# A change to a kernel

A Trainium2 kernel in Tile. Each change is traced through the code before it is run; then its result is given, and at the end why.

## The inputs

From the reference program:

~~~python
D_MODEL = 1024
BATCH = 1
SEQ = 256
DEPTH = 2
CHUNK = 64
EPS = 1e-6
ROPE_BASE = 10000.0
RET_HEADS = 4
RET_DK = 128
RET_DV = 128
RET_WIDTH = RET_HEADS * RET_DV
CONV_CH = 512
CONV_GROUPS = 8
CONV_K = 31
SG_CH = 512
SG_GROUPS = 4
SG_BLOCK = 128
SC_CH = 512
SC_GROUPS = 8
SC_K = 3
D_FF = 2816
N_EXPERTS = 8
TOP_K = 2
D_EXPERT = 3584
MOE_BLOCK = 256
EVEN_IN = 2 * RET_HEADS * RET_DK + 2 * RET_WIDTH + 2 * CONV_CH
ODD_IN = 2 * SG_CH + 3 * SC_CH
N_EVEN = (DEPTH + 1) // 2
N_ODD = DEPTH // 2
kernel_name = 'hybrid_retention_conformer_gmlp_shortconv_moe'
_first_inputs = setup_inputs
_narrow_inputs = setup_inputs
~~~

The reference program's inputs, by name, type and shape:

~~~text
x: float32 [1, 256, 1024]
e_norm_mix: float32 [1, 1024]
e_w_in: float32 [1, 1024, 3072]
e_ret_gn: float32 [1, 512]
e_dw_w: float32 [1, 31, 512]
e_dw_b: float32 [1, 512]
e_cv_ln_g: float32 [1, 512]
e_cv_ln_b: float32 [1, 512]
e_w_out: float32 [1, 1024, 1024]
e_norm_ffn: float32 [1, 1024]
e_ffn_gate: float32 [1, 1024, 2816]
e_ffn_up: float32 [1, 1024, 2816]
e_ffn_down: float32 [1, 2816, 1024]
o_norm_mix: float32 [1, 1024]
o_w_in: float32 [1, 1024, 2560]
o_sg_ln_g: float32 [1, 512]
o_sg_ln_b: float32 [1, 512]
o_sg_w: float32 [1, 4, 128, 128]
o_sg_b: float32 [1, 4, 128]
o_sc_w: float32 [1, 3, 512]
o_w_out: float32 [1, 1024, 1024]
o_norm_ffn: float32 [1, 1024]
o_router: float32 [1, 1024, 8]
o_exp_gate: float32 [1, 8, 1024, 3584]
o_exp_up: float32 [1, 8, 1024, 3584]
o_exp_down: float32 [1, 8, 3584, 1024]
final_norm: float32 [1024]
~~~

## The kernel

This version passes the check below. Parts that the changes do not touch are left out, as marked.

~~~python
from contextlib import ExitStack
import numpy as np
import concourse.bass as bass
import concourse.tile as tile
from concourse import mybir
from concourse.bass import ds
from concourse._compat import with_exitstack
F32 = mybir.dt.float32
F32R = mybir.dt.float32r
I32 = mybir.dt.int32
BF16 = mybir.dt.bfloat16
AF = mybir.ActivationFunctionType
OP = mybir.AluOpType
AX = mybir.AxisListType
PSUM = bass.MemoryType.PSUM
P = 128
T = 256
TB = 2
D = 1024
KB = D // P
EPS = 1e-6
CHUNK = 64
HEADS = 4
CH = 512
CB = CH // P
TAPS = 31
PAD = 32
SC_K = 3
FF = 2816
NE = 8
DE = 3584
CW = 512
N_RAW = 7
N_HI = 4
N_LO = 4
LEAD = 3
LOADS = 9
FIRST = 2
LOAD_A = 5
LOAD_B = 6
FINE = 4
WARM = (7, 4)
START_WARM = (12, 10)
CAPS = (64, 96, 96, 96, 96, 64, 64, 64)
ORDER = (0, 1, 2, 5, 3, 4, 6, 7)
STRIP = 32
PAIR = 256
CUTS = {(96, 2048): [e for b in range(3) for e in
# ... lines 49 to 57 left out
BANKS = {(96, 2048): (512, 512, 512), (96, 1536): (512, 512, 128), (64, 2048): (512, 512), (64, 1536): (512, 256)}
PLAIN = {(96, 1536): (3, 4)}
def plain(form, u):
    return u in PLAIN.get(form, ())
def hidden_at(form, u, k, g):
    c = PAIR * u + (128 * k if plain(form, u) else 0)
    for q, g_, c0, n, bank, o0 in CUTS[form]:
        if g_ == g and c0 <= c < c0 + n:
            o = o0 + c - c0
            return bank, o // 128 + (0 if plain(form, u) else k), q
    raise KeyError((form, u, k, g))
def turned_plain(form, bank, o):
    kinds = {plain(form, c // PAIR) for q, g, c0, n, b, o0 in CUTS[form] if b == bank
             for c in range(c0, c0 + n, 128) if o <= o0 + c - c0 < o + PAIR}
    assert len(kinds) == 1, (form, bank, o)
    return kinds.pop()
DOWN = {96: [(0, 0, 0, 0, 512, 0), (0, 1, 1, 0, 512, 0), (0, 2, 2, 0, 512, 0),
# ... lines 75 to 77 left out
PE_TAPS = 9
TAP_CUTS = (6, 4, 16, 13, 13, 11, 10)
SCR = {"even": 7, "ffn": 5, "late": 6}
def f32(ap):
    return ap.bitcast(F32)
class Weights:
    def __init__(self, nc, pool, units, whole):
        self.nc, self.pool, self.units, self.whole = nc, pool, units, whole
        self.raw, self.parts = {}, {}
        self.loaded = self.split = self.used = 0
        self.place, self.begun = {}, {}
    def _pieces(self, i):
        n = self.units[i][0][0]
        m = max(1, n // 2) if i < FIRST or i >= len(self.units) - FINE else n
        return [slice(k, k + m) for k in range(0, n, m)]
    def _load(self, i):
        shape, src = self.units[i]
        if i in self.place:
            raw = self.place.pop(i)()[:, :shape[0] * shape[1]].rearrange("p (k n) -> p k n", k=shape[0])
        else:
            raw = self.pool.tile([P] + shape, F32, name="raw", tag="raw", bufs=N_RAW)
# ... lines 99 to 107 left out
    def load_to(self, n):
        while self.loaded < min(n, len(self.units)):
            self._load(self.loaded)
            self.loaded += 1
    def split_to(self, n):
        while self.split < min(n, len(self.units)):
            self.split_one()
    def split_one(self):
        i = self.split
        self.split += 1
        self.load_to(i + 1)
        if i in self.whole:
            return
        if i not in self.begun:
            self.begin(i)
        for high, low in self.begun.pop(i):
            high()
            low()
    def begin(self, i):
        raw = self.raw.pop(i)
        shape = [P] + self.units[i][0]
        hi = self.pool.tile(shape, F32R, name="hi", tag="hi", bufs=N_HI)
        lo = self.pool.tile(shape, F32R, name="lo", tag="lo", bufs=N_LO)
        self.parts[i] = (hi, lo)
        def high(k):
            self.nc.scalar.copy(hi[:, k, :], raw[:, k, :])
        def low(k):
            self.nc.vector.tensor_tensor(lo[:, k, :], raw[:, k, :], f32(hi[:, k, :]), OP.subtract)
        self.begun[i] = [(lambda k=k: high(k), lambda k=k: low(k)) for k in self._pieces(i)]
        return self.begun[i]
    def high_ahead(self, i):
        for high, low in self.begin(i):
            high()
        self.begun[i] = [(lambda: None, low) for _, low in self.begun[i]]
    def take(self):
        i = self.used
        self.used += 1
        return self.raw.pop(i) if i in self.whole else self.parts.pop(i)
    def next(self):
        self.load_to(self.used + LOADS)
        self.split_to(self.used + LEAD)
        return self.take()
def three_products(nc, ps, xh, xl, wh, wl, ks, first, last):
    n = 0
    total = 3 * len(ks)
    for a, b in ks:
        for x in (xh, xl):
            nc.tensor.matmul(ps, x(a), wh(b), start=(first and n == 0), stop=(last and n == total - 1))
            n += 1
    for a, b in ks:
        nc.tensor.matmul(ps, xh(a), wl(b), start=False, stop=(last and n == total - 1))
        n += 1
def overflow(nc, pool, wpool, small, w_gate, w_up, w_down, e, rank, wgt, slot, hn, h, ident,
             ps_gu, ps_t, ps_acc, scr, n_chunks):
    rk = small.tile([P, TB, 1], F32, name="rk2")
    nc.vector.tensor_copy(rk, rank[:, :, ds(e, 1)])
    wg = small.tile([P, TB, 1], F32, name="wg2")
    nc.vector.tensor_copy(wg, wgt[:, :, ds(e, 1)])
    oh = pool.tile([P, TB, P], F32, name="oh2", tag="scr", bufs=SCR["late"])
    for tb in range(TB):
        nc.vector.tensor_scalar(oh[:, tb, :], slot, rk[:, tb, :], None, op0=OP.is_equal)
    xe = pool.tile([P, KB, P], F32, name="xe2", tag="y0")
    for half in range(2):
# ... lines 171 to 178 left out
    for tb in range(TB):
        nc.tensor.transpose(t[:, tb * P:(tb + 1) * P], oh[:, tb, :], ident)
    ot = pool.tile([P, T], F32, name="ot2", tag="swT")
    nc.scalar.copy(ot, t[:, :T])
    def weights(w, shape, **kw):
        raw = wpool.tile([P] + shape, F32, name="raw", tag="raw", bufs=N_RAW)
        nc.sync.dma_start(raw, w.rearrange("(k p) n -> p k n", p=P))
        return raw
    acc = [ps_acc(), ps_acc()]
    for c in range(n_chunks):
# ... lines 189 to 204 left out
        hT = pool.tile([P, 4, P], F32, name="hh2", tag=f"hid{c % 2}")
# ... lines 206 to 214 left out
    y = pool.tile([P, D], F32, name="y2", tag="y1")
    for half in range(2):
        nc.scalar.copy(y[:, half * CW:(half + 1) * CW], acc[half])
    for tb in range(TB):
        for half in range(2):
# ... lines 220 to 233 left out
):
    nc = tc.nc
    def row(ap1, n):
        return bass.AP(tensor=ap1.tensor, offset=ap1.offset, ap=[[0, P], [1, n]])
    def cols(w, k0, nk, c0, n):
        return w[k0 * P:(k0 + nk) * P, c0:c0 + n].rearrange("(k p) n -> p k n", p=P)
    units = []
    def add_cols(w, c0, n):
        if n > 256:
            units.append(([4, n], cols(w, 0, 4, c0, n)))
            units.append(([4, n], cols(w, 4, 4, c0, n)))
        else:
            units.append(([8, n], cols(w, 0, 8, c0, n)))
    def add_rows(w, k0, nk):
        for k in range(k0, k0 + nk, 2):
            units.append(([2, D], cols(w, k, 2, 0, D)))
    HC = CH // 2
# ... lines 251 to 253 left out
    EV = {"q": 0, "k": 1, "v": 2, "g": 3}
    OD = {"v": 1, "cg": 3, "hv": 4, "u": 0, "bg": 2}
# ... lines 256 to 267 left out
    NCH = DE // CW
    PARTS = [(0, 2048), (2048, DE - 2048)]
    steps = [(place, p) for place in ORDER for p in PARTS]
    regs = {}
    def of_expert(w, place, view):
        def src():
            return view(w[0] if place == 0 else w[ds(regs[place], 1)].rearrange("o k n -> (o k) n"))
        return src
    def add_expert(w, place, p):
        for k in range(KB):
            units.append(([1, p[1]], of_expert(w, place, lambda m, k=k: cols(m, k, 1, *p))))
    def add_down(place, p):
        for u in range(p[1] // PAIR):
            rows = slice(p[0] + u * PAIR, p[0] + (u + 1) * PAIR)
            order = "(k p) n -> p k n" if plain((CAPS[place], p[1]), u) else "(p k) n -> p k n"
            units.append(([2, D], of_expert(o_exp_down[0], place,
                                            lambda m, rows=rows, order=order: m[rows].rearrange(order, k=2))))
    first_unit = len(units)
    for i, (place, p) in enumerate(steps):
# ... lines 287 to 293 left out
    consts = ctx.enter_context(tc.tile_pool(name="consts", bufs=1))
    wpool = ctx.enter_context(tc.tile_pool(name="weights", bufs=1))
    psum = ctx.enter_context(tc.tile_pool(name="psum", bufs=1, space=PSUM))
    W = Weights(nc, wpool, units, whole)
    def ps_gu():
        return psum.tile([P, CW], F32, name="gu", tag="gu", bufs=4)
    def ps_t():
        return psum.tile([P, CW], F32, name="pt", tag="pt", bufs=2)
    def ps_acc():
        return psum.tile([P, CW], F32, name="acc", tag="acc", bufs=2)
    h = consts.tile([P, TB, D], F32, name="h")
    xr = x.rearrange("b (n p) d -> p (b n) d", p=P)
    ident = consts.tile([P, P], F32, name="ident")
    gains = [consts.tile([n * KB, P], F32, name=f"gains{n}") for n in (1, 3)]
    gT = consts.tile([P, 4 * KB], F32, name="gT")
    eps_t = consts.tile([P, 1], F32, name="eps_t")
    nc.vector.memset(eps_t, EPS)
    tri = consts.tile([P, 2, P], BF16, name="tri")
    nc.vector.memset(tri, 1.0)
    def keep_warm(n, t):
        ps = ps_gu()
        for _ in range(n):
            nc.tensor.matmul(ps[:, :2 * P], t[:, 0, :], t.rearrange("p a b -> p (a b)"), start=True, stop=True)
    def load_gain(g, to):
        nc.sync.dma_start(to, g[0].rearrange("(k p) -> k p", p=P))
    def turn_gains(i, c0):
        n = gains[i].shape[0]
        t = ps_t()
        nc.tensor.transpose(t[:, :n], gains[i], ident[:n, :n])
        nc.vector.tensor_copy(gT[:, c0:c0 + n], t[:, :n])
# ... lines 324 to 328 left out
    for tb, half in ((1, 0), (0, 1), (1, 1)):
        nc.sync.dma_start(h[:, tb, halves[half]], xr[:, tb, halves[half]])
    W.load_to(4)
    def load_row(pool, ap1, tag):
        t = pool.tile([P, D], F32, name="grow", tag=tag)
        nc.sync.dma_start(t, row(ap1, D))
        return t
    def rsqrt(dst, src, scale=1.0):
        nc.scalar.activation(dst, src, AF.Sqrt, bias=eps_t, scale=scale)
        nc.vector.reciprocal(dst, dst)
    def split(src, hi, lo):
        nc.scalar.copy(hi, src)
        nc.vector.tensor_tensor(lo, src, f32(hi), OP.subtract)
    small = ctx.enter_context(tc.tile_pool(name="small", bufs=1))
    def scr(pool, name):
        return pool.tile([P, CW], F32, name=name, tag="scr", bufs=SCR[pool.name])
    def blocks(t):
        return t.rearrange("p (k n) -> p k n", n=P)
    def tok(tb):
        return slice(tb * P, (tb + 1) * P)
    def transpose4(src, n=4):
        t = ps_t()
        for j in range(n):
            nc.tensor.transpose(t[:, j * P:(j + 1) * P], src[:, j * P:(j + 1) * P], ident)
        return t
    def transpose_split(src, hi, lo, k0, tb, n=4):
        tv = blocks(transpose4(src, n)[:, :n * P])
        split(tv, hi[:, k0:k0 + n, tok(tb)], lo[:, k0:k0 + n, tok(tb)])
    class Norm:
        def __init__(self, pool, which):
            self.pool, self.which = pool, which
            self.hi = consts.tile([P, KB, T], F32R, name="xh", tag="xh")
            self.lo = consts.tile([P, KB, T], F32R, name="xl", tag="xl")
            self.ss = small.tile([P, TB], F32, name="ss", tag="ss", bufs=2)
            self.rstd = small.tile([P, TB], F32, name="rstd", tag="rstd", bufs=2)
        def high(self, tb, half):
            k0 = half * 4
            t = transpose4(h[:, tb, half * CW:(half + 1) * CW])
            hg = blocks(scr(self.pool, "hg"))
            g = gT[:, self.which * KB + k0:self.which * KB + k0 + 4]
            nc.vector.tensor_tensor(hg, blocks(t), g[:, :, None].to_broadcast([P, 4, P]), OP.mult)
            s = (slice(None), slice(k0, k0 + 4), tok(tb))
            nc.scalar.copy(self.hi[s], hg)
            return lambda: nc.vector.tensor_tensor(self.lo[s], hg, f32(self.hi[s]), OP.subtract)
        def prep(self, tb):
            for low in [self.high(tb, half) for half in range(2)]:
                low()
        def stats(self, tb):
            sq_ = self.pool.tile([P, D], F32, name="sqscr", tag="hid1" if self.pool.name == "late" else "big")
            nc.scalar.activation(sq_, h[:, tb, :], AF.Square, accum_out=self.ss[:, tb:tb + 1])
        def finish(self):
            rsqrt(self.rstd, self.ss, 1.0 / D)
    def project(nm, n=CW, between=None, take=W.next, early=False):
        pss = [ps_gu(), ps_gu()]
        if n > 256:
# ... lines 384 to 388 left out
        for tb in range(TB):
# ... lines 390 to 399 left out
    def add_to_h(pss, tb):
        for half in range(2):
            c = slice(half * CW, (half + 1) * CW)
            nc.vector.tensor_tensor(h[:, tb, c], pss[half], h[:, tb, c], OP.add)
    def rows_product(yh, yl, nk, after):
        pss = [[ps_gu(), ps_gu()] for _ in range(TB)]
        nu = nk // 2
        def unit(u, w, tb):
            for half in range(2):
                c = slice(half * CW, (half + 1) * CW)
                three_products(nc, pss[tb][half], lambda k: yh[:, k, tok(tb)], lambda k: yl[:, k, tok(tb)],
                               lambda k: w[0][:, k, c], lambda k: w[1][:, k, c],
                               [(2 * u + k, k) for k in range(2)], u == 0, u == nu - 1)
# ... lines 413 to 417 left out
        for tb in range(TB):
# ... lines 419 to 422 left out
    with tc.tile_pool(name="even", bufs=1) as pool, tc.manual_schedule():
# ... lines 424 to 426 left out
        prm = pool.tile([P, 2, P], F32, name="prm")
# ... lines 428 to 431 left out
        rot = pool.tile([P, TB, 2, CHUNK], F32, name="rot")
        nc.sync.dma_start(rot, c_rot)
        W.load_to(N_RAW)
        decay = pool.tile([P, HEADS, 3 * P], F32, name="decay")
        mean_m = pool.tile([P, P], F32, name="mean_m")
        nc.vector.memset(mean_m, 1.0 / CH)
        cpad = pool.tile([P, CB, PAD + T], F32, name="cpad")
# ... lines 439 to 444 left out
        def start(tb, u, k):
            three_products(nc, pab[tb], lambda j: nm.hi[:, j, tok(tb)], lambda j: nm.lo[:, j, tok(tb)],
                           lambda j: w01[u][0][:, j, :], lambda j: w01[u][1][:, j, :],
                           [(4 * u + j, j) for j in (k, k + 1)], u == 0 and k == 0, u == 1 and k == 2)
# ... lines 449 to 458 left out
        for tb in range(TB):
# ... lines 460 to 476 left out
        for tb in range(TB):
            for k in (0, 2):
                start(tb, 1, k)
        def gated(ps, hc):
            for tb in range(TB):
                s_ = sig[tb][:, hc * HC:(hc + 1) * HC]
                nc.scalar.activation(s_, ps[tb][:, HC:], AF.Sigmoid, scale=rstd[:, tb:tb + 1])
                nc.vector.scalar_tensor_tensor(s_, ps[tb][:, :HC], rstd[:, tb:tb + 1], s_,
                                               op0=OP.mult, op1=OP.mult)
        def conv_in(hc):
            for tb in range(TB):
                t = transpose4(sig[tb][:, hc * HC:(hc + 1) * HC], 2)
                nc.scalar.copy(cpad[:, 2 * hc:2 * hc + 2, PAD + tb * P:PAD + (tb + 1) * P], blocks(t[:, :HC]))
# ... lines 490 to 496 left out
        pc = pool.tile([P, 2, P], F32, name="pc")
        def params():
            t = ps_t()
            nc.tensor.transpose(t[:, :TAPS * CB], prm[:TAPS * CB, 0, :], ident[:TAPS * CB, :TAPS * CB])
            nc.tensor.transpose(t[:, P:P + 4 * CB], prm[:4 * CB, 1, :], ident[:4 * CB, :4 * CB])
            nc.vector.tensor_copy(pc[:, 0, :TAPS * CB], t[:, :TAPS * CB])
            nc.vector.tensor_copy(pc[:, 1, :4 * CB], t[:, P:P + 4 * CB])
            conv_in(0)
            turn_gains(1, KB)
        pab = project(nm, take=W.take, between=params)
        conv = pool.tile([P, CB, T], F32, name="conv")
        def tap_in(b, j):
            return (cpad[:, b, PAD - (TAPS - 1) + j:PAD - (TAPS - 1) + j + T],
                    pc[:, 0, j * CB + b:j * CB + b + 1])
        todo = [(b, j) for b in range(CB) for j in range(PE_TAPS, TAPS)]
        def taps(n):
            for _ in range(min(n, len(todo))):
                b, j = todo.pop(0)
                src, wj = tap_in(b, j)
                if j == PE_TAPS:
                    nc.vector.tensor_scalar(conv[:, b, :], src, wj, pc[:, 1, b:b + 1],
                                            op0=OP.mult, op1=OP.add)
                else:
                    nc.vector.scalar_tensor_tensor(conv[:, b, :], src, wj, conv[:, b, :],
                                                   op0=OP.mult, op1=OP.add)
        pcv = [ps_acc(), ps_acc()]
        def diagonals(b):
            res = []
            for j in range(PE_TAPS):
                dg = pool.tile([P, P], F32, name="dg", tag="dg", bufs=PE_TAPS)
                nc.scalar.activation(dg, ident, AF.Copy, scale=pc[:, 0, j * CB + b:j * CB + b + 1])
                res.append(dg)
            return res
        def tensor_taps(b, dgs):
            for j in range(PE_TAPS):
                nc.tensor.matmul(pcv[b // 2][:, (b % 2) * T:(b % 2 + 1) * T], dgs[j], tap_in(b, j)[0],
                                 start=(j == 0), stop=(j == PE_TAPS - 1))
        def rotate(ps, tb):
            z = scr(pool, "z").rearrange("p (a b c) -> p a b c", a=HEADS, b=2)
            nc.scalar.activation(z.rearrange("p a b c -> p (a b c)"), ps[tb], AF.Copy, scale=rstd[:, tb:tb + 1])
            cos = rot[:, tb, 0:1, :].to_broadcast([P, 2, CHUNK])[:, None].to_broadcast([P, HEADS, 2, CHUNK])
            sin = rot[:, tb, 1:2, :].to_broadcast([P, HEADS, CHUNK])
            z1 = scr(pool, "z1").rearrange("p (a b c) -> p a b c", a=HEADS, b=2)
            z2 = scr(pool, "z2").rearrange("p (a b c) -> p a b c", a=HEADS, b=2)
            nc.vector.tensor_tensor(z1, z, cos, OP.mult)
            nc.vector.scalar_tensor_tensor(z2[:, :, 0, :], z[:, :, 1, :], -1.0, sin, op0=OP.mult, op1=OP.mult)
            nc.vector.tensor_tensor(z2[:, :, 1, :], z[:, :, 0, :], sin, OP.mult)
            nc.vector.tensor_tensor(z1, z1, z2, OP.add)
            return z1.rearrange("p a b c -> p (a b c)")
        def turned(z, dst, tb):
            nc.scalar.copy(dst[:, :, tok(tb)], blocks(transpose4(z)))
        qT = pool.tile([P, HEADS, T], F32, name="qT", tag="qT")
        kT = pool.tile([P, HEADS, T], F32, name="kT", tag="kT")
# ... lines 550 to 581 left out
        vv = pool.tile([P, TB, CH], F32, name="vv", tag="vv")
        for tb in range(TB):
# ... lines 584 to 591 left out
        def values():
            for tb in range(TB):
                pr.append(ps_t())
                for hd in range(HEADS):
                    c = slice(hd * P, (hd + 1) * P)
                    if tb == 0:
                        nc.tensor.matmul(pr[tb][:, c], decay[:, hd, :P], vv[:, 0, c], start=True, stop=True)
                    else:
                        nc.tensor.matmul(pr[tb][:, c], decay[:, hd, P:2 * P], vv[:, 0, c], start=True, stop=False)
                        nc.tensor.matmul(pr[tb][:, c], decay[:, hd, 2 * P:], vv[:, 1, c], start=False, stop=True)
# ... lines 602 to 604 left out
        st = pool.tile([P, TB, HEADS, 6], F32, name="st")
        mv = pool.tile([P, TB, HEADS, 2], F32, name="mv")
        rs = pool.tile([P, TB, HEADS], F32, name="rs")
        rn = [scr(pool, "rn") for _ in range(TB)]
        for tb in range(TB):
            for hd in range(HEADS):
                nc.vector.bn_stats(st[:, tb, hd, :], pr[tb][:, hd * P:(hd + 1) * P])
        for tb in range(TB):
# ... lines 613 to 617 left out
        nm_ = pool.tile([P, TB, HEADS], F32, name="nm_")
        nc.vector.scalar_tensor_tensor(nm_, mv[:, :, :, 0], -1.0, rs, op0=OP.mult, op1=OP.mult)
        for tb in range(TB):
# ... lines 621 to 626 left out
        for tb in range(TB):
            nc.scalar.activation(gg[tb], pg[tb], AF.Silu, scale=rstd[:, tb:tb + 1])
            nc.vector.tensor_tensor(rn[tb], rn[tb], gg[tb], OP.mult)
        yr = pool.tile([P, HEADS, T], F32, name="yr", tag="qT")
        for tb in range(TB):
# ... lines 632 to 641 left out
        def retained(tb, halves=(0, 1)):
            for half in halves:
                c = slice(half * CW, (half + 1) * CW)
                for k in range(4):
                    nc.tensor.matmul(pss[tb][half], yr[:, k, tok(tb)], wo[k // 2][:, k % 2, c],
                                     start=(k == 0), stop=False)
        def convolved(tb, half):
            c = slice(half * CW, (half + 1) * CW)
            for u, (wh, wl) in enumerate(wc):
                three_products(nc, pss[tb][half], lambda k: sh[:, k, tok(tb)], lambda k: sl[:, k, tok(tb)],
                               lambda k: wh[:, k, c], lambda k: wl[:, k, c],
                               [(2 * u + k, k) for k in range(2)], False, u == 1)
# ... lines 654 to 658 left out
        sq = pool.tile([P, CB, T], F32, name="sq", tag="big")
        sh = pool.tile([P, CB, T], F32R, name="sh", tag="kT")
        sl = pool.tile([P, CB, T], F32R, name="sl", tag="vv")
        cr = pool.tile([P, T], F32, name="cr")
        pm = ps_t()
        for tb in range(TB):
# ... lines 665 to 667 left out
        for tb in range(TB):
# ... lines 669 to 674 left out
        for tb in range(TB):
# ... lines 676 to 679 left out
        for tb in range(TB):
# ... lines 681 to 685 left out
        for tb in range(TB):
# ... lines 687 to 692 left out
        for half in range(2):
# ... lines 694 to 699 left out
        def between():
            nm.prep(1)
            W.load_to(W.used + 4)
            W.split_to(W.used + 2)
        pg = project(nm, between=between, take=W.take, early=True)
    with tc.tile_pool(name="ffn", bufs=1) as pool:
        nm.pool = pool
        for tb in range(TB):
# ... lines 708 to 710 left out
        fh = pool.tile([P, FF // P, T], F32R, name="fh")
        fl = pool.tile([P, FF // P, T], F32R, name="fl")
# ... lines 713 to 727 left out
    with tc.tile_pool(name="late", bufs=1) as pool:
        nm.pool = pool
        for tb in range(TB):
# ... lines 731 to 737 left out
        rw = consts.tile([P, KB, NE], F32, name="rw")
# ... lines 739 to 742 left out
        slot = consts.tile([P, P], F32, name="slot")
        nc.sync.dma_start(slot, c_slot)
        DW = NE * NE + NE
        pairs = pool.tile([NE, DW], F32, name="pairs")
        nc.sync.dma_start(pairs, c_pairs)
        thr = consts.tile([P, TB, NE, NE], F32, name="thr")
# ... lines 749 to 755 left out
        pc = pool.tile([P, CB * 4], F32, name="opc")
# ... lines 757 to 760 left out
        swT = pool.tile([P, CB, P], F32, name="swT", tag="swT")
        nc.vector.tensor_copy(swT, t.rearrange("p (k n) -> p k n", n=P))
        nc.vector.memset(swT[CHUNK:, :, :CHUNK], 0.0)
        yh = pool.tile([P, KB, T], F32R, name="oyh", tag="y0")
        yl = pool.tile([P, KB, T], F32R, name="oyl", tag="y1")
        OPAD = 4
        x1 = pool.tile([P, 2 * D], F32, name="spad", tag="x1")
        x2 = pool.tile([P, 2 * D], F32, name="vn", tag="x2")
        pv = project(nm)
        vn = x2[:, :D].rearrange("p (t c) -> p t c", t=TB)
        for tb in range(TB):
            nc.scalar.activation(vn[:, tb, :], pv[tb], AF.Gelu_apprx_tanh, scale=rstd[:, tb:tb + 1])
            st = pool.tile([P, 6], F32, name="ost", tag="ost", bufs=2)
            mv = pool.tile([P, 2], F32, name="omv", tag="omv", bufs=2)
            rs = pool.tile([P, 1], F32, name="ors", tag="ors", bufs=2)
# ... lines 776 to 783 left out
        for tb in range(TB):
# ... lines 785 to 790 left out
        for tb in range(TB):
# ... lines 792 to 807 left out
        for tb in range(TB):
# ... lines 809 to 820 left out
        for tb in range(TB):
# ... lines 822 to 826 left out
            nc.vector.tensor_tensor(y_, t.rearrange("p (k n) -> p k n", n=P), sconv[:, :, s], OP.mult)
            split(y_, yh[:, CB:, s], yl[:, CB:, s])
        hn = consts.tile([P, TB, D], F32, name="hn", tag="xh")
        pl = [ps_acc(), ps_acc()]
        rss = small.tile([P, TB], F32, name="rss")
        rrs = small.tile([P, TB], F32, name="rrs")
        lg = small.tile([P, TB, NE], F32, name="lg")
        ots = pool.tile([P, 2, T], F32R, name="ots", tag="swT")
        lgT = scr(pool, "lgT")[:NE, :T]
        def scale_half(hT, half):
            g = gT[:, 3 * KB + half * 4:3 * KB + half * 4 + 4]
            nc.vector.tensor_tensor(hT[0], hT[1], g[:, :, None].to_broadcast([P, 4, P]), OP.mult)
        def turn_half(tb, half, scale=True):
            t = transpose4(h[:, tb, half * CW:(half + 1) * CW])
            hT = (blocks(scr(pool, "hT")), blocks(t))
            if not scale:
                return hT
            scale_half(hT, half)
            return hT[0]
        def logits(tb, half, hT):
            for k in range(4):
                nc.tensor.matmul(pl[tb][:NE, :P], rw[:, half * 4 + k, :], hT[:, k, :],
                                 start=(half == 0 and k == 0), stop=(half == 1 and k == 3))
        def factor(tb):
            sq_ = pool.tile([P, D], F32, name="sqscr", tag="hid1")
            nc.scalar.activation(sq_, h[:, tb, :], AF.Square, accum_out=rss[:, tb:tb + 1])
            nc.scalar.activation(rrs[:, tb:tb + 1], rss[:, tb:tb + 1], AF.Sqrt, bias=eps_t, scale=1.0 / D)
        def normed(tb, halves=(0, 1)):
            if halves[0] == 0:
                nc.vector.reciprocal(rrs[:, tb:tb + 1], rrs[:, tb:tb + 1])
            for half in halves:
                s = slice(half * CW, (half + 1) * CW)
                nc.vector.scalar_tensor_tensor(hn[:, tb, s], h[:, tb, s], rrs[:, tb:tb + 1], grow[:, s],
                                               op0=OP.mult, op1=OP.mult)
        def rt(name, n=NE):
            return small.tile([P, TB, n], F32, name=name)
        def wide(t):
            return t.to_broadcast([P, TB, NE])
        def one_hot(place, of):
            oh = rooms["oh"]
            for tb in range(TB):
                nc.vector.tensor_scalar(oh[:, tb, :], slot, of[:, tb, place:place + 1], None, op0=OP.is_equal)
            ohs[place] = oh
        with tc.manual_schedule():
            ob = [[ps_gu(), ps_gu()] for _ in range(TB)]
            def out_group(u, w, tb, half):
                c = slice(half * CW, (half + 1) * CW)
                three_products(nc, ob[tb][half], lambda k: yh[:, k, tok(tb)], lambda k: yl[:, k, tok(tb)],
                               lambda k: w[0][:, k, c], lambda k: w[1][:, k, c],
                               [(2 * u + k, k) for k in range(2)], u == 0, u == KB // 2 - 1)
            def add_half(tb, half):
                c = slice(half * CW, (half + 1) * CW)
                nc.vector.tensor_tensor(h[:, tb, c], ob[tb][half], h[:, tb, c], OP.add)
            for u in range(KB // 2 - 2):
                w = W.next()
                for tb in range(TB):
                    for half in range(2):
                        out_group(u, w, tb, half)
            last = [(KB // 2 - 2 + i, W.next() if i == 0 else W.take()) for i in range(2)]
            W.split_to(W.used + 2)
            r2 = pool.tile([P, 2 * D], F32, name="rooms2", tag="x2")
            n = KB * max(CAPS)
            rooms = {"xe": [r2[:, i * n:(i + 1) * n].rearrange("p (k n) -> p k n", k=KB) for i in range(2)],
                     "oh": r2[:, 2 * n:2 * n + TB * P].rearrange("p (t n) -> p t n", t=TB)}
            homes = ([lambda: wpool.tile([P, 2 * D], F32, name="raw", tag="raw", bufs=N_RAW)] * N_RAW +
                     [lambda: pool.tile([P, 2 * D], F32, name="raw_x1", tag="x1")] +
                     [lambda: consts.tile([P, 2 * D], F32, name="raw_xl", tag="xl")] +
                     [lambda tag=tag: wpool.tile([P, 2 * D], F32, name="raw_" + tag, tag=tag, bufs=4)
                      for _ in range(4) for tag in ("hi", "lo")] +
                     [lambda tag=tag: pool.tile([P, 2 * D], F32, name="raw_" + tag, tag=tag) for tag in ("y0", "y1")])
# ... lines 897 to 934 left out
            diff = small.tile([P, TB, NE, NE], F32, name="diff")
# ... lines 936 to 939 left out
            both = small.tile([P, TB, NE], BF16, name="both")
# ... lines 941 to 952 left out
        gate_of = {}
        def by_place(dst, src, sel):
            for tb in range(src.shape[1]):
                t = pool.tile([P, NE, NE], F32, name="picks", tag="picks", bufs=2)
                nc.vector.tensor_tensor(t, sel, src[:, tb:tb + 1, :].to_broadcast([P, NE, NE]), OP.mult)
                nc.vector.tensor_reduce(dst[:, tb, :], t, axis=AX.X, op=OP.add)
        def places():
# ... lines 960 to 962 left out
            cnt = pool.tile([P, 1, NE], F32, name="cnt")
            nc.vector.tensor_copy(cnt[:, 0, :], pn[:, :NE])
            key = pool.tile([P, NE], F32, name="key")
            nc.vector.tensor_copy(key, cnt[:, 0, :])
            nc.vector.tensor_scalar(key[:, 0:1], key[:, 0:1], 2.0 * T, None, op0=OP.add)
            less = pool.tile([P, NE, NE], F32, name="less")
# ... lines 969 to 971 left out
            at = pool.tile([P, 1, NE], F32, name="at")
            nc.vector.tensor_reduce(at[:, 0, :], less, axis=AX.X, op=OP.add)
            one = pool.tile([P, 1, NE], F32, name="one")
            nc.vector.tensor_scalar(one, at, 1.0, None, op0=OP.add)
            sel = pool.tile([P, NE, NE], F32, name="sel")
            nc.vector.tensor_tensor(sel, one.to_broadcast([P, NE, NE]),
                                    slot[:, :NE, None].to_broadcast([P, NE, NE]), OP.is_equal)
            idx = pool.tile([P, 1, NE], F32, name="idx")
            by_place(idx, slot[:, None, :NE], sel)
            nc.vector.tensor_scalar(idx, idx, -1.0, None, op0=OP.add)
            idx_i = pool.tile([P, NE], I32, name="idx_i")
# ... lines 983 to 988 left out
            capacity = pool.tile([P, 1, NE], F32, name="capacity")
            nc.vector.tensor_scalar(capacity, at, float(CAPS.index(64, 1)), None, op0=OP.is_ge)
            nc.vector.tensor_scalar(one, at, 0.0, None, op0=OP.is_equal)
            nc.vector.tensor_tensor(capacity, capacity, one, OP.add)
            nc.vector.tensor_scalar(capacity, capacity, -float(96 - 64), 96.0, op0=OP.mult, op1=OP.add)
            nc.vector.tensor_tensor(cnt, cnt, capacity, OP.subtract)
            most = pool.tile([P, 1], F32, name="most")
            nc.vector.tensor_reduce(most, cnt[:, 0, :], axis=AX.X, op=OP.max)
            nc.vector.tensor_scalar(most, most, 0.0, None, op0=OP.max)
            most_i = pool.tile([P, 1], I32, name="most_i")
            nc.vector.tensor_copy(most_i, most)
            beyond = rt("beyond")
            for tb in range(TB):
                nc.vector.tensor_tensor(beyond[:, tb, :], rank[:, tb, :], capacity[:, 0, :], OP.subtract)
            gate_of.update(sel=sel, ranks=ranks, beyond=beyond, most_i=most_i)
        def gates():
            first, second, top = rt("first"), rt("second"), rt("top", 2)
            picked = rt("picked")
            nc.vector.tensor_scalar(first, standing, 0.0, None, op0=OP.is_equal)
            nc.vector.tensor_scalar(second, standing, 1.0, None, op0=OP.is_equal)
            nc.vector.tensor_reduce(top[:, :, 0:1], lg, axis=AX.X, op=OP.max)
            nc.vector.tensor_tensor(picked, lg, second, OP.mult)
            nc.vector.tensor_reduce(top[:, :, 1:2], picked, axis=AX.X, op=OP.add)
            dd, gt = rt("dd", 1), rt("gt", 2)
            nc.vector.tensor_tensor(dd, top[:, :, 1:2], top[:, :, 0:1], OP.subtract)
            nc.vector.tensor_tensor(dd, dd, rrs[:, :, None], OP.mult)
            nc.scalar.activation(gt[:, :, 1:2], dd, AF.Exp)
            nc.vector.tensor_scalar(dd, gt[:, :, 1:2], 1.0, None, op0=OP.add)
            nc.vector.reciprocal(gt[:, :, 0:1], dd)
            nc.vector.tensor_tensor(gt[:, :, 1:2], gt[:, :, 1:2], gt[:, :, 0:1], OP.mult)
            wgt = rt("wgt")
            nc.vector.tensor_tensor(wgt, first, wide(gt[:, :, 0:1]), OP.mult)
            nc.vector.tensor_tensor(second, second, wide(gt[:, :, 1:2]), OP.mult)
            nc.vector.tensor_tensor(wgt, wgt, second, OP.add)
            wgts = rt("wgts")
            by_place(wgts, wgt, gate_of["sel"])
            gate_of.update(wgt=wgt, wgts=wgts)
        with tc.manual_schedule():
            XE, OT, later = {}, {}, []
            def gather_part(place, xe, half):
                n = CAPS[place]
                t = ps_t()
                for j in range(4):
                    k = half * 4 + j
                    for tb in range(TB):
                        for q in range(0, P, STRIP):
                            nc.tensor.matmul(t[q:q + STRIP, j * n:(j + 1) * n],
                                             hn[:, tb, k * P + q:k * P + q + STRIP],
                                             ohs[place][:, tb, :n], start=(tb == 0), stop=(tb == 1))
                src = t[:, :4 * n].rearrange("p (k n) -> p k n", n=n)
                if half:
                    nc.vector.tensor_copy(xe[:, half * 4:half * 4 + 4, :n], src)
                else:
                    nc.scalar.copy(xe[:, half * 4:half * 4 + 4, :n], src)
            def gather_last(place):
                oh = ohs.pop(place)
                t = ps_t()
                for tb in range(TB):
                    nc.tensor.transpose(t[:, tok(tb)], oh[:, tb, :], ident)
                OT[place] = ots[:, ORDER.index(place) % 2, :]
                nc.scalar.copy(OT[place], t[:, :T])
            def gather(place):
                xe = XE[place] = rooms["xe"][ORDER.index(place) % 2]
                return [lambda i=i: gather_part(place, xe, i) for i in range(2)] + [lambda: gather_last(place)]
            def results(place, acc, half):
                yh = pool.tile([P, CW], F32R, name="eyh", tag="scr", bufs=SCR["late"])
                yl = pool.tile([P, CW], F32R, name="eyl", tag="scr", bufs=SCR["late"])
                n = CAPS[place]
                if half == 0:
                    nc.scalar.copy(yh[:n], acc[0][:n, :])
                    nc.vector.tensor_tensor(yl[:n], acc[0][:n, :], f32(yh[:n]), OP.subtract)
                    return yh, yl
                y = scr(pool, "ey")
                if n == 96:
                    nc.vector.tensor_copy(y[:96, :256], acc[1][:96, :256])
                    nc.scalar.copy(y[0:32, 256:], acc[0][96:, :256])
                    nc.vector.tensor_copy(y[32:64, 256:], acc[0][96:, 256:])
                    nc.scalar.copy(y[64:96, 256:], acc[1][96:, :256])
                else:
                    nc.vector.tensor_copy(y[:64], acc[0][64:, :])
                split(y[:n], yh[:n], yl[:n])
                return yh, yl
            def scatter_half(place, parts, half):
                n = CAPS[place]
                s = slice(half * CW, (half + 1) * CW)
                for tb in range(TB):
                    t = ps_t()
                    for i, y in enumerate(parts):
                        nc.tensor.matmul(t, OT[place][:n, tok(tb)], y[:n], start=(i == 0), stop=(i == 1))
                    nc.vector.scalar_tensor_tensor(h[:, tb, s], t, gate_of["wgts"][:, tb, place:place + 1],
                                                   h[:, tb, s], op0=OP.mult, op1=OP.add)
            def scatter(place, acc):
                parts = [results(place, acc, half) for half in range(2)]
                return [lambda half=half: scatter_half(place, parts[half], half) for half in range(2)]
            def unit(products, extra=None):
                W.load_to(W.used + ahead)
                products(W.take())
                if extra is not None:
                    extra()
                elif later:
                    later.pop(0)()
            def project_step(place, p):
# ... lines 1091 to 1093 left out
                def products(k):
                    def emit(raw):
                        for q, g, c0, n, a, o0 in CUTS[form]:
                            nc.tensor.matmul(ps[a][q * STRIP:(q + 1) * STRIP, o0:o0 + n],
                                             xe[:, k, g * STRIP:(g + 1) * STRIP], raw[:, 0, c0:c0 + n],
                                             start=(k == 0 and o0 == 0), stop=(k == KB - 1), skip_group_check=True)
                    return emit
                for k in range(KB):
                    unit(products(k))
                return ps
            def down_step(place, p, hT, acc):
                form = CAPS[place], p[1]
                def products(u):
                    def emit(raw):
                        for k in range(2):
                            for bank, q, g, c0, n, o0 in DOWN[CAPS[place]]:
                                a, j, r = hidden_at(form, u, k, g)
                                o = j * P + r * STRIP
                                nc.tensor.matmul(acc[bank][q * STRIP:(q + 1) * STRIP, o0:o0 + n],
                                                 hT[:, a * CW + o:a * CW + o + STRIP], raw[:, k, c0:c0 + n],
                                                 start=(p[0] == 0 and u == 0 and k == 0 and o0 == 0),
                                                 stop=(p[0] > 0 and u == p[1] // PAIR - 1 and k == 1),
                                                 skip_group_check=True)
                    return emit
                for u in range(p[1] // PAIR):
                    unit(products(u))
            def turn(form, sgs, hT, banks):
                ts = []
                for a in banks:
                    t = ps_t()
                    for o in range(0, BANKS[form][a], PAIR):
                        straight = turned_plain(form, a, o)
                        for k in range(min(2, (BANKS[form][a] - o) // P)):
                            src = sgs[a][:, o + k * P:o + (k + 1) * P] if straight else sgs[a][:, o + k:o + PAIR:2]
                            nc.tensor.transpose(t[:, o + k * P:o + (k + 1) * P], src, ident)
                    ts.append(t)
                for i, (a, t) in enumerate(zip(banks, ts)):
                    n = BANKS[form][a]
                    if i:
                        nc.vector.tensor_copy(hT[:, a * CW:a * CW + n], t[:, :n])
                    else:
                        nc.scalar.copy(hT[:, a * CW:a * CW + n], t[:, :n])
            fss = small.tile([P, TB, 2], F32, name="fss")
            fs = small.tile([P, TB, 1], F32, name="fs")
            outr = out.rearrange("b (n p) d -> p (b n) d", p=P)
            def final_half(hgs, half, out_gain):
                s = slice(half * CW, (half + 1) * CW)
                for tb in range(TB):
                    nc.scalar.activation(scr(pool, "sqo"), h[:, tb, s], AF.Square, accum_out=fss[:, tb, half:half + 1])
                    nc.vector.tensor_tensor(hgs[tb][:, s], h[:, tb, s], out_gain[:, s], OP.mult)
            def final_out(hgs):
                nc.vector.tensor_tensor(fs, fss[:, :, 0:1], fss[:, :, 1:2], OP.add)
                rsqrt(fs, fs, 1.0 / D)
                for half in range(2):
                    s = slice(half * CW, (half + 1) * CW)
                    nc.vector.tensor_scalar(hgs[0][:, s], hgs[0][:, s], fs[:, 0, :], None, op0=OP.mult)
                    nc.scalar.activation(hgs[1][:, s], hgs[1][:, s], AF.Copy, scale=fs[:, 1, :])
                    for tb in range(TB):
                        nc.sync.dma_start(outr[:, tb, s], hgs[tb][:, s])
            todo_ = gather(0)
            todo_[0]()
            todo_[1]()
            later += [todo_[2], places, gates]
            acc = was = None
            for i, (place, p) in enumerate(steps):
                form = CAPS[place], p[1]
                if p == PARTS[-1] and i + 1 < len(steps):
                    nxt = steps[i + 1][0]
                    one_hot(nxt, gate_of["ranks"])
                    later += gather(nxt)
                pg = project_step(place, p)
                sgs = []
                for ps, n in zip(pg, BANKS[form]):
                    sg = scr(pool, "esg")
                    nc.scalar.activation(sg[:, :n], ps[:, :n], AF.Silu)
                    sgs.append(sg)
# ... lines 1170 to 1172 left out
                hT = pool.tile([P, sum(BANKS[96, p[1]])], F32, name="hx", tag=f"hid{i % 2}")
# ... lines 1174 to 1176 left out
                if was is not None:
                    wplace, wp, whT = was
                    if acc is None:
                        acc = [ps_acc(), ps_acc()]
                    down_step(wplace, wp, whT, acc)
                    if wp == PARTS[-1]:
                        later[0:0] = scatter(wplace, acc)
                        acc = None
                was = place, p, hT
            while later:
                later.pop(0)()
            wplace, wp, whT = was
            nc.scalar.activation(fs, eps_t[:, :, None].to_broadcast([P, TB, 1]), AF.Sqrt)
            down_step(wplace, wp, whT, acc)
            hgo = homes[(len(units) - first_unit) % ahead]().rearrange("p (t d) -> p t d", t=TB)
            hgs = [hgo[:, tb] for tb in range(TB)]
            out_gain = W.take()[:, 0, :]
            steps_ = scatter(wplace, acc)
            for half in range(2):
                steps_[half]()
                final_half(hgs, half, out_gain)
            final_out(hgs)
            most_r = nc.values_load(gate_of["most_i"][0:1, 0:1], min_val=0, max_val=T)
            beyond = gate_of["beyond"]
            def more():
                with tc.For_i(0, NE, 1) as e:
                    overflow(nc, pool, wpool, small, o_exp_gate[0], o_exp_up[0], o_exp_down[0], e,
                             beyond, gate_of["wgt"], slot, hn, h, ident, ps_gu, ps_t, ps_acc, scr, NCH)
            with tc.If(most_r > 0):
                more()
                with tc.If(most_r > P):
                    nc.vector.tensor_scalar(beyond, beyond, -float(P), None, op0=OP.add)
                    more()
                hgo = pool.tile([P, TB, D], F32, name="hgo2", tag="y0")
                hgs = [hgo[:, tb] for tb in range(TB)]
                out_gain = load_row(pool, final_norm, "y1")
                for half in range(2):
                    final_half(hgs, half, out_gain)
                final_out(hgs)
def _constants():
    f = np.float32
    half = CHUNK
    freqs = np.power(f(10000.0), -np.arange(half, dtype=f) / f(half)).astype(f)
    ang = (np.arange(T, dtype=f)[:, None] * freqs[None, :]).astype(f)
    rot = np.stack([np.cos(ang), np.sin(ang)], 1).astype(f)
    rot = np.ascontiguousarray(rot.reshape(TB, P, 2, half).transpose(1, 0, 2, 3))
    i = np.arange(T, dtype=np.float64)
    dec = np.zeros((HEADS, T, T))
    for hd in range(HEADS):
        g = 1.0 - 2.0 ** (-5.0 - hd)
        dt = i[None, :] - i[:, None]
        ch = i // CHUNK
        dec[hd] = np.where(ch[None, :] == ch[:, None], g ** np.abs(dt),
                           np.where(ch[None, :] > ch[:, None], g ** np.maximum(dt, 0.0), 0.0))
    dec *= 128.0 ** -0.5
    decay = np.concatenate([dec[:, :P, :], dec[:, P:, P:]], -1).transpose(1, 0, 2)
    p = np.arange(P)
    e8 = np.eye(NE, dtype=f)
    tri = np.stack([p[:, None] < p[None, :], np.ones((P, P), bool)], 1)
    return {
        "c_ident": np.eye(P, dtype=f),
        "c_rot": rot,
        "c_decay": np.ascontiguousarray(decay.astype(f)),
        "c_tri": np.ascontiguousarray(tri.astype(f)),
        "c_slot": np.ascontiguousarray(np.broadcast_to((p + 1).astype(f), (P, P))),
        "c_thr": np.ascontiguousarray(np.broadcast_to(np.where(
            np.arange(NE)[None, :] < np.arange(NE)[:, None], 0.0, np.finfo(f).tiny).astype(f), (P, TB, NE, NE))),
        "c_pairs": np.concatenate([(e8[:, None, :] - e8[:, :, None]).reshape(NE, NE * NE), e8], 1),
    }
_INS = ['x', 'e_norm_mix', 'e_w_in', 'e_ret_gn', 'e_dw_w', 'e_dw_b', 'e_cv_ln_g', 'e_cv_ln_b', 'e_w_out',
# ... lines 1247 to 1249 left out
_CONSTS = ['c_ident', 'c_rot', 'c_decay', 'c_tri', 'c_slot', 'c_thr', 'c_pairs']
_OUTS = [((1, T, D), 'float32')]
def kernel(**inputs):
# ... lines 1253 to 1260 left out
    for name in _INS + _CONSTS:
        a = given[name]
        arrays[f"in_{name}_dram"] = a
        args.append(nc.dram_tensor(f"in_{name}_dram", a.shape, _mybir.dt.from_np(a.dtype), kind="ExternalInput").ap())
    for i, (shape, dtype) in enumerate(_OUTS):
        dt = _mybir.dt.from_np(np.dtype(dtype))
        args.append(nc.dram_tensor(f"out_{i}_dram", shape, dt, kind="ExternalOutput").ap())
# ... lines 1268 to 1272 left out
~~~

## The check

Each version is built for the chip and then run in the instruction-level simulator with its race detector on. The run must end, and the outputs must be finite and agree with the reference within bounds. A version can fail by a data race, a semaphore race, a deadlock, NaN or inf, wrong values, a read of memory that it has not written, or a refusal by the build. The simulator fills memory that was never written with NaN and refuses most reads of bytes that still belong to an earlier tile. Tile gives a tile its slot at its first write; tiles of one tag take their slots in the order in which the code first writes them, while other ready work may be reordered; a deadlock over slots is found when the kernel is built.

## Change 1, to the kernel above

~~~diff
--- before.py
+++ after.py
@@ -864,8 +864,11 @@
             return t.to_broadcast([P, TB, NE])
         def one_hot(place, of):
             oh = rooms["oh"]
+            n = P // 2 if place == ORDER[-1] else P
             for tb in range(TB):
-                nc.vector.tensor_scalar(oh[:, tb, :], slot, of[:, tb, place:place + 1], None, op0=OP.is_equal)
+                for c in range(0, P, n):
+                    nc.vector.tensor_scalar(oh[:, tb, c:c + n], slot[:, :n], of[:, tb, place:place + 1], None,
+                                            op0=OP.is_equal)
             ohs[place] = oh
         with tc.manual_schedule():
             ob = [[ps_gu(), ps_gu()] for _ in range(TB)]
@@ -1025,6 +1028,7 @@
             gate_of.update(wgt=wgt, wgts=wgts)
         with tc.manual_schedule():
             XE, OT, later = {}, {}, []
+            slot_gate = small.tile([P, 1], F32, name="slot_gate")
             def gather_part(place, xe, half):
                 n = CAPS[place]
                 t = ps_t()
@@ -1045,6 +1049,11 @@
                 t = ps_t()
                 for tb in range(TB):
                     nc.tensor.transpose(t[:, tok(tb)], oh[:, tb, :], ident)
+                if place == ORDER[-1]:
+                    for tb in range(TB):
+                        nc.tensor.matmul(t[:, T:T + 1], oh[:, tb, :], gate_of["wgts"][:, tb, place:place + 1],
+                                         start=(tb == 0), stop=(tb == 1))
+                    nc.vector.tensor_copy(slot_gate, t[:, T:T + 1])
                 OT[place] = ots[:, ORDER.index(place) % 2, :]
                 nc.scalar.copy(OT[place], t[:, :T])
             def gather(place):
@@ -1136,20 +1145,23 @@
             fss = small.tile([P, TB, 2], F32, name="fss")
             fs = small.tile([P, TB, 1], F32, name="fs")
             outr = out.rearrange("b (n p) d -> p (b n) d", p=P)
-            def final_half(hgs, half, out_gain):
+            def final_gain(hgs, tb, half, src, out_gain):
                 s = slice(half * CW, (half + 1) * CW)
-                for tb in range(TB):
-                    nc.scalar.activation(scr(pool, "sqo"), h[:, tb, s], AF.Square, accum_out=fss[:, tb, half:half + 1])
-                    nc.vector.tensor_tensor(hgs[tb][:, s], h[:, tb, s], out_gain[:, s], OP.mult)
-            def final_out(hgs):
-                nc.vector.tensor_tensor(fs, fss[:, :, 0:1], fss[:, :, 1:2], OP.add)
-                rsqrt(fs, fs, 1.0 / D)
-                for half in range(2):
-                    s = slice(half * CW, (half + 1) * CW)
-                    nc.vector.tensor_scalar(hgs[0][:, s], hgs[0][:, s], fs[:, 0, :], None, op0=OP.mult)
-                    nc.scalar.activation(hgs[1][:, s], hgs[1][:, s], AF.Copy, scale=fs[:, 1, :])
-                    for tb in range(TB):
-                        nc.sync.dma_start(outr[:, tb, s], hgs[tb][:, s])
+                nc.scalar.activation(scr(pool, "sqo"), src, AF.Square, accum_out=fss[:, tb, half:half + 1])
+                nc.vector.tensor_tensor(hgs[tb][:, s], src, out_gain[:, s], OP.mult)
+            def final_out(hgs, tb):
+                nc.vector.tensor_tensor(fs[:, tb, :], fss[:, tb, 0:1], fss[:, tb, 1:2], OP.add)
+                rsqrt(fs[:, tb, :], fs[:, tb, :], 1.0 / D)
+                nc.vector.tensor_scalar(hgs[tb][:, :CW], hgs[tb][:, :CW], fs[:, tb, :], None, op0=OP.mult)
+                nc.scalar.activation(hgs[tb][:, CW:], hgs[tb][:, CW:], AF.Copy, scale=fs[:, tb, :])
+                nc.sync.dma_start(outr[:, tb, :], hgs[tb])
+            def last_rows(place, acc):
+                y = acc[0]
+                yh = pool.tile([P, CW], F32R, name="eyh", tag="scr", bufs=SCR["late"])
+                yl = pool.tile([P, CW], F32R, name="eyl", tag="scr", bufs=SCR["late"])
+                nc.scalar.activation(yh, y, AF.Copy, scale=slot_gate)
+                nc.vector.scalar_tensor_tensor(yl, y, slot_gate, f32(yh), op0=OP.mult, op1=OP.subtract)
+                return yh, yl
             todo_ = gather(0)
             todo_[0]()
             todo_[1]()
@@ -1191,11 +1203,19 @@
             hgo = homes[(len(units) - first_unit) % ahead]().rearrange("p (t d) -> p t d", t=TB)
             hgs = [hgo[:, tb] for tb in range(TB)]
             out_gain = W.take()[:, 0, :]
-            steps_ = scatter(wplace, acc)
-            for half in range(2):
-                steps_[half]()
-                final_half(hgs, half, out_gain)
-            final_out(hgs)
+            sums = [[ps_gu(), ps_gu()] for _ in range(TB)]
+            quarters = [(tb, half) for tb in range(TB) for half in range(2)]
+            for tb, half in quarters:
+                nc.tensor.matmul(sums[tb][half], ident, h[:, tb, half * CW:(half + 1) * CW], start=True, stop=False)
+            parts = last_rows(wplace, acc)
+            for tb, half in quarters:
+                rows = slice(half * P // 2, (half + 1) * P // 2)
+                for i, y in enumerate(parts):
+                    nc.tensor.matmul(sums[tb][half], OT[wplace][rows, tok(tb)], y[rows, :],
+                                     start=False, stop=(i == 1))
+                final_gain(hgs, tb, half, sums[tb][half], out_gain)
+                if half:
+                    final_out(hgs, tb)
             most_r = nc.values_load(gate_of["most_i"][0:1, 0:1], min_val=0, max_val=T)
             beyond = gate_of["beyond"]
             def more():
@@ -1203,6 +1223,8 @@
                     overflow(nc, pool, wpool, small, o_exp_gate[0], o_exp_up[0], o_exp_down[0], e,
                              beyond, gate_of["wgt"], slot, hn, h, ident, ps_gu, ps_t, ps_acc, scr, NCH)
             with tc.If(most_r > 0):
+                for tb, half in quarters:
+                    nc.vector.tensor_copy(h[:, tb, half * CW:(half + 1) * CW], sums[tb][half])
                 more()
                 with tc.If(most_r > P):
                     nc.vector.tensor_scalar(beyond, beyond, -float(P), None, op0=OP.add)
@@ -1210,9 +1232,10 @@
                 hgo = pool.tile([P, TB, D], F32, name="hgo2", tag="y0")
                 hgs = [hgo[:, tb] for tb in range(TB)]
                 out_gain = load_row(pool, final_norm, "y1")
-                for half in range(2):
-                    final_half(hgs, half, out_gain)
-                final_out(hgs)
+                for tb, half in quarters:
+                    final_gain(hgs, tb, half, h[:, tb, half * CW:(half + 1) * CW], out_gain)
+                    if half:
+                        final_out(hgs, tb)
 def _constants():
     f = np.float32
     half = CHUNK
~~~

### Trace

1. The diff, hunk by hunk.
- `one_hot`: for place 7 (`ORDER[-1]`), `n = 64`; `oh[:, tb, 0:64]` and `oh[:, tb, 64:128]` are both compared with `slot[:, :64]`.
- New `small` tile `slot_gate`, [128, 1] fp32.
- `gather_last(7)`: two matmuls into `t[:, 256:257]` (tag `pt`), reading `oh` and `wgts`, then a VectorE copy into `slot_gate`, just before ScalarE's copy of `t[:, :T]`.
- `final_half` becomes `final_gain(…, src, …)`; `final_out` works per `tb` with one DMA; new `last_rows` takes `eyh`, `eyl` (tag `scr`) from `acc[0]`.
- The tail: four `gu` tiles `sums`, seeded by `ident` × `h`, then scatter matmuls on partitions 0–63 or 64–127; `final_gain` reads `sums` from PSUM.
- Inside `tc.If(most_r > 0)`: `sums` is copied into `h`.
- The branch's final pass uses the new functions on `h`.

2. Is the doubled one-hot right? `c_slot` holds `p + 1` along the free axis, so `slot[:, :64]` is 1..64. With `range(0, 128, 64)`, c = 0 and 64; column j and column j + 64 mark the token of rank j + 1. `CAPS[7] = 64`, so `gather_part` reads `ohs[7][:, tb, :64]`, unchanged from before. For other places n = 128, one trip, the same instruction as before. A token of rank above 64 matches no column and is left to `overflow`. Every column of `oh` is written.

3. What does the matmul into `t[:, T:T + 1]` give? lhsT is `oh[:, tb, :]`, [128 tokens, 128 slots]; rhs is [128 tokens, 1]. The output on partition s is the gate of the token in slot s mod 64, summed over both `tb`, and 0 for an empty slot. Both operands are fp32 in SBUF, and column 256 lies inside the 512-column bank. `wgts` is written in `gates`, queued in `later` at trip 0. `gather(7)` is queued at i = 13 (place 6, last part), and `later` pops one item per unit, so `gate_of["wgts"]` exists long before.

4. Does `start=(tb == 0)` damage the transposes in the same bank? The Trainium skill, PSUM — Partial Sum Buffer, states that a first matmul clears the written-bits of the bank and not its data. Columns 0–255 keep `oh` transposed. The tb = 1 matmul finds column 256's bit set and adds, and no other matmul enters that bank between the two.

5. Can VectorE's read of column 256 overlap ScalarE's `nc.scalar.copy(OT[place], t[:, :T])`? These are two engines reading disjoint columns of one bank, which collides on the chip. Both address the one tile `t`, and Tile serialises same-bank pairs of different engines within a tensor. The matmuls also write that bank, so both copies come after them. This pair is ordered.

6. Does `acc[0]` hold both output halves on all 128 partitions? The passing `results` reads `acc[0][:n, :]` for half 0 and `acc[0][64:, :]` for half 1 when n = 64. Partitions 0–63 are therefore columns 0–511 of slots 0–63, and partitions 64–127 are columns 512–1023. `last_rows` scales partition s by `slot_gate[s]`, which step 3 shows repeats after 64. `yh` is the scaled row in F32R, the dtype `split` already writes from ScalarE. `yl = y * slot_gate - f32(yh)` has one PSUM tensor input, one SBUF input and a pointer scalar, all starting at partition 0. `yl` reads `yh`, which orders the two readers of the bank.

7. The quarters by hand. `OT[7]` is `ots[:, 1, :]`, with rows s and s + 64 equal.
- (0, 0): lhsT `OT[0:64, 0:128]`, rhs `y[0:64, :]`, into `sums[0][0]`.
- (0, 1): rows 64:128 for both operands, into `sums[0][1]`.
- (1, 1): `OT[64:128, 128:256]`, into `sums[1][1]`.

`half * P // 2` evaluates as (half·128)//2, giving 0 and 64. Both operands start on the same partition, 0 or 64, which the Trainium skill, TensorE: Matmul & The Clock Gate, lists among legal tile positions. Each sum is h + gate × y, the value `scatter_half` formed.

8. Do two row tiles write one bank at once? Rows 0–63 go only to `sums[tb][0]` and rows 64–127 only to `sums[tb][1]`, separate live tiles in separate banks. The remaining pair is the 128-row seed and the later 64-row matmul in the same bank, which Tile orders only by queue. That same skill page says matmuls start and end in program order. In between stand the other seeds and the wait for `yh`. The simulator's detector could still flag the change of tiling in one bank; the Trainium skill does not say whether it does.

9. Flags: the seed has `start=True` over all 512 columns and 128 partitions, so the bits are set, and the two `start=False` matmuls add. `stop` falls on i = 1. The seed is fp32 and the followers F32R; each matmul has operands of one dtype, and accumulation is fp32. `h` is final by then: place 6's scatter is queued at i = 14 and popped by the first units of i = 15.

10. Slots. `gu` has 4 slots and `sums` takes all four. The last up-projection tiles are read by lines in `1170 to 1176`, which are left out and issued before the tail; nothing in the tail feeds them. Inside the branch `overflow` takes `ps_gu()`. The four copies into `h` come first and are the last readers of `sums`, so the slots free inside the branch before `more()`. The old tail read `h` and `beyond` across the branch but freed no shared slot this way, so the release of a PSUM tile inside an `If` rests on the builder. The printed order holds no cycle.

11. `scr` has 6 slots in `late`. The tail writes `eyh`, `eyl` and four `sqo`, six in all, against ten before. `sqo` has no reader, and `eyh`, `eyl` depend on no `sqo`, so no slot wait closes on itself.

12. `final_gain` on PSUM. ScalarE squares `sums[tb][half]` while VectorE multiplies it by `out_gain`. Both are reads of one bank in one tile, serialised as in step 5. The `tensor_tensor` has one PSUM input. `final_out(hgs, tb)` runs at half = 1, after both `fss[:, tb, 0:1]` and `fss[:, tb, 1:2]` are written. `eps_t` and `fs[:, tb, :]` are both [128, 1]. The DMA reads both halves of `hgs[tb]` after both scalings, 4 KiB per partition.

13. Removed: `scatter(wplace, acc)` for place 7, with its `pt` tiles and its writes to `h`. Only the branch needs the updated `h`, and the new copies write it before `overflow` adds to it. SBUF grows by one padded [128, 1] tile.

14. Weighing. No fault is certain on the printed lines. Possible ones, in order met: a build objection to `sums` being freed inside the branch (step 10), then a bank conflict reported for step 8 or step 12. The riskiest new access is the branch's read of `sums`, closed by the copies standing before `more()`. The version should pass.

Verdict before the run: it passes the check (chance of passing: 66 in 100).

### Result

The version deadlocked.

~~~text
DeadlockException: Deadlock detected!
Tile gu_9505 (needed by I-9458, BassTileLoopBlock from kernel.py::1222) is waiting for a slot of tag 'gu' (without tag= or offset=, a tile's tag is its name) of pool 'psum' (bufs=4); all of that tag's slots are held by gu_9395, gu_9396, gu_9397, gu_9398.
If the tiles on a line above must be live at the same time, raise bufs= for their tag or give some of them another tag.
  line 1291, in kernel: with _tile.TileContext(nc) as tc:
~~~

## Trying a fix

The message comes from the build: `BassTileLoopBlock` I-9458, line 1222, is the `tc.For_i` in `more()`, whose `overflow` receives `ps_gu`. It needs gu_9505, while gu_9395 to gu_9398 hold all four slots of `gu`. Those four are the tiles of `sums`. The change made the copies into `h` their last readers and put them inside `tc.If(most_r > 0)`. Step 10 expected the slots to come free between these copies and `more()`; the message shows them still held at the loop. Likely their release waits for the whole `If`, which contains the loop that waits for the slots. The last reads must therefore precede the `If`. Other tags give no room: `gu`, `pt` and `acc` already fill the eight PSUM banks.

~~~diff
--- before.py
+++ after.py
@@ -1217,4 +1217,6 @@
                 if half:
                     final_out(hgs, tb)
+            for tb, half in quarters:
+                nc.vector.tensor_copy(h[:, tb, half * CW:(half + 1) * CW], sums[tb][half])
             most_r = nc.values_load(gate_of["most_i"][0:1, 0:1], min_val=0, max_val=T)
             beyond = gate_of["beyond"]
@@ -1224,6 +1226,4 @@
                              beyond, gate_of["wgt"], slot, hn, h, ident, ps_gu, ps_t, ps_acc, scr, NCH)
             with tc.If(most_r > 0):
-                for tb, half in quarters:
-                    nc.vector.tensor_copy(h[:, tb, half * CW:(half + 1) * CW], sums[tb][half])
                 more()
                 with tc.If(most_r > P):
~~~

All accesses to `sums` now end before the `If`, so its four slots can be released before the loop asks for `gu`. The copies stand after both `final_out` calls, add no tile, and still give `overflow` the updated `h`. They now run without overflow too, where nothing later reads `h`. The remaining risk is a fault the build stopped short of: the 64-row products into the 128-row seeded banks, or the gate column beside the transposes. Passing is likely. Chance of passing: 82 in 100.

The patched version passed the check.

The run confirms that the build gets past the slot wait and that the check passes; the patched version was not run on a chip. The patch cures the fault for the check and keeps the PSUM-sourced tail. It gives up the conditional copies: all four now run even when `most_r` is 0. The second `more()`, inside `tc.If(most_r > P)`, is covered by the same move; the printed lines show no other place to mend.

## Why change 1 failed

Tile schedules an `If` block as one discrete unit, so a tile from outside that is read inside it keeps its slot until the block ends, and the block cannot end before its loop. The rule is read from the message together with the passing run. Before the change the loop stood there too, but no `gu` tile allocated outside the branch was read inside it.

On a chip. The build stops while the instructions are being ordered, so no program exists and nothing reaches a chip.

The trace in hindsight. Step 10 reached the place and closed it wrongly: "so the slots free inside the branch before `more()`", then "The printed order holds no cycle". It took the last reader in the printed order for the point of release. A count would have settled it: four `sums`, each read inside the block, plus at least one tile that `overflow` takes through `ps_gu`, make at least five for `bufs=4`. Step 14 listed this first among possible faults, yet called the read "closed by the copies standing before `more()`".

Step 11 miscounted the old tail: `results` takes 2 + 3 tiles and `final_half` 4, so nine, not ten. Step 14 lists a bank conflict as possible for steps 8 and 12. The patched version keeps both sets of lines, and the simulator reported none there. Tile serialises the two readers of step 12; for the matmuls of step 8, ordered by the queue alone, the run settles nothing about the chip.

To carry over. When a change uses a pool tile inside a `tc.If` although it was first written outside, count its slot as held until the block ends. Add the most tiles of the same tag that the block itself must hold at once: a sum above `bufs` deadlocks.
